# A change to a kernel

A Trainium2 kernel in raw Bass. Each change is traced through the code before it is run; then its result is given, and at the end why.

## The inputs

From the reference program:

~~~python
D_MODEL = 1024
BATCH = 1
SEQ = 512
DEPTH = 2
CHUNK = 64
Q_BLOCK = 128
D_MIX = D_MODEL
SSD_WIDTH = D_MIX // 2
SSD_HEAD_DIM = 64
SSD_HEADS = SSD_WIDTH // SSD_HEAD_DIM
SSD_GROUPS = 2
SSD_HPG = SSD_HEADS // SSD_GROUPS
SSD_STATE = 128
SSD_CONV = 4
SSD_CONV_DIM = SSD_WIDTH + 2 * SSD_GROUPS * SSD_STATE
SSD_IN = SSD_WIDTH + SSD_CONV_DIM + SSD_HEADS
FOX_WIDTH = D_MIX // 4
FOX_HEAD_DIM = 64
FOX_HEADS = FOX_WIDTH // FOX_HEAD_DIM
FOX_IN = 3 * FOX_WIDTH + FOX_HEADS
SCONV_WIDTH = D_MIX - SSD_WIDTH - FOX_WIDTH
SCONV_K = 3
SCONV_IN = 3 * SCONV_WIDTH
D_IN_PROJ = SSD_IN + FOX_IN + SCONV_IN
D_FF = 2816
ALPHA = (2 * DEPTH) ** 0.25
BETA = (8 * DEPTH) ** -0.25
LN_EPS = 1e-5
RMS_EPS = 1e-5
N_SUB = 3
_first_inputs = first_inputs
_narrow_inputs = first_inputs
GRID_W = 64
CTX_LEN = 256
N_MIXERS = 2
GQA_HEADS = 16
GQA_KV_HEADS = 4
GQA_GROUP = GQA_HEADS // GQA_KV_HEADS
GQA_HEAD_DIM = D_MODEL // GQA_HEADS
MLA_HEADS = 16
MLA_Q_RANK = (3 * D_MODEL) // 8
def setup_inputs(seed=0):
    out = dict(first_inputs(seed))
    for name, value in second_inputs(seed + 1).items():
        if name != "x":
            out[name + "_2"] = value
    return out
def setup_inputs(seed=0):
    import zlib
    import numpy as np
    out = dict(_drawn_inputs(seed))
    spreads = {}
    factors = {'fox_f_bias': 4.432,
     'ctx_2': 4.912,
     'gqa_q_norm_2': 8.0,
     'gqa_k_norm_2': 8.0,
     'mla_q_norm_2': 8.0,
     'mla_kv_norm_2': 8.0}
    for name, (base, spread) in spreads.items():
        noise = np.random.default_rng([zlib.crc32(name.encode()), seed]).standard_normal(out[name].shape)
        drawn = base * np.exp(spread * noise) if base else spread * noise
        out[name] = __import__('jax').numpy.asarray(drawn.astype(out[name].dtype))
    for name, factor in factors.items():
        out[name] = (out[name] * factor).astype(out[name].dtype)
    return out
~~~

## The kernel

This version passes the check below. Parts that the changes do not touch are left out, as marked.

~~~python
from contextlib import ExitStack
import concourse.bass as bass
from concourse import mybir
F32 = mybir.dt.float32
F32R = mybir.dt.float32r
ALU = mybir.AluOpType
ACT = mybir.ActivationFunctionType
AX_X = mybir.AxisListType.X
P = 128
D = 1024
DC = D // P
SEQ = 512
CTX = 256
KEYS = SEQ + CTX
HALF = 256
NT_OF = {"lat": SEQ, "ctx": CTX}
GROUPS = ((0, 1), (1, 2), (2, 4), (4, 6), (6, 8))
# ... lines 18 to 24 stand in the diff
RAW = 4
UNROLL = 4
ALPHA = float((2 * DEPTH) ** 0.25)
LN_EPS, RMS_EPS, NORM_EPS = 1e-5, 1e-5, 1e-6
SSD_H, SSD_P = 8, 64
FOX_H, HD = 4, 64
XBC, FQ, FK, Z, CG, XIN, BG = 0, 8, 10, 12, 16, 18, 20
NPROJ, NX = 22, 8
NEG = -1e30
GQA_KV = 4
HEADS = 16
ROPE = 32
QC, KVC = 3, 2
MOD = 24
ADA_UNITS = MOD // 2
DIRECT = (0, 4, 2, 6, 3)
IN_ORDER = (0, 4, 6, 2, 3)
EARLY = (1, 5, 7)
SUMS_BANK = {0: 6, 4: 6, 2: 4, 6: 4, 3: 5, 1: 7, 5: 7, 7: 7}
LOG1P = [1.0 / (2 * k + 1) for k in range(8)]
class Linear:
    def __init__(self, name, n, tpu, kc, evac, out=P, streams=("lat",), src="h", row=0, dst=None):
        self.name, self.n, self.tpu, self.kc, self.evac, self.out = name, n, tpu, kc, evac, out
        self.streams, self.src, self.row, self.dst = streams, src, row, dst
        self.ada = []
        self.width = tpu * kc * out
        self.tiles = row if row else tpu
        self.events = 1 if evac == "gateup" else self.tiles
        self.nbuf = 4 if row or (self.tiles >= 2 and len(streams) == 1) else 2
        self.norm = None
        self.extra = 0
        self.gate = {}
        self.halved = None
class Seg:
    def __init__(self, lo, hi, m, u0, a0, p0):
        self.lo, self.hi, self.m, self.u0, self.a0, self.p0 = lo, hi, m, u0, a0, p0
class Part:
    def __init__(self, st, c0, idx, nidx):
        self.st, self.c0, self.idx, self.nidx = st, c0, idx, nidx
        self.cs = slice(c0, c0 + HALF)
class Norm:
    def __init__(self, name, eps, m, streams=("lat",)):
# ... lines 67 to 72 stand in the diff
    def lin(*a, **k):
        s.append(("lin", Linear(*a, **k)))
    def norm(*a):
        s.append(("norm", Norm(*a)))
    def ffn(l, which):
        for g, nc in enumerate(FF_GROUPS):
# ... lines 79 to 85 stand in the diff
        lin(f"mix_x_{l}", NX // 2, 2, DC, "copy", dst="proj")
        lin(f"mix_dt_{l}", 1, 1, DC, "copy", out=SSD_H + FOX_H)
        lin(f"mix_v_{l}", 1, 1, DC, "rowcopy", out=FOX_H * HD, row=4, dst="vrow")
        lin(f"mix_p_{l}", (NPROJ - NX) // 2, 2, DC, "copy")
        s[-1][1].nbuf = 2
        lin(f"mix_out_{l}", DC // 2, 2, DC, "resid")
        norm(f"b1_{l}_1", LN_EPS, 3 * l + 2)
        ffn(l, 2)
        norm(f"b1_{l}_2", LN_EPS, 3 * l + 3)
    lin("gqa_q", DC // 2, 2, DC, "copy", streams=both, dst="q")
    lin("gqa_k", 1, 2, DC, "copy", streams=both, dst="k")
    lin("gqa_v", 1, 1, DC, "rowcopy", out=GQA_KV * HD, row=6, streams=both, dst="gv")
    s.append(("gqa",))
    lin("gqa_o", DC // 2, 2, DC, "resid", streams=both)
    norm("b2_0_0", NORM_EPS, 7, both)
    for g in range(FF2 // P // G2):
        lin(f"mlp_in_0_{g}", G2 // 2, 2, DC, "relu2", streams=both)
        lin(f"mlp_out_0_{g}", DC // 2, 2, G2, "resid", src="hid", streams=both)
    norm("b2_0_1", NORM_EPS, 8, both)
    lin("mla_ckv", 1, KVC, DC, "copy", streams=both, dst="ckv")
    lin("mla_kpe", 1, 1, DC, "copy", streams=both, dst="kpe")
    lin("mla_cq", QC, 1, DC, "copy", dst="cq")
    lin("mla_v", 2, 1, KVC, "rowcopy", out=512, row=6, streams=both, src="ckvn", dst="mv")
    lin("mla_qpe", 1, 4, QC, "copy", src="cqn", dst="qpe")
    lin("mla_q", 2, 4, QC, "copy", src="cqn", dst="mq")
    lin("mla_k", 1, 8, KVC, "copy", streams=both, src="ckvn", dst="mk")
    s.append(("mla",))
    lin("mla_o", DC // 2, 2, DC, "resid")
    norm("b2_1_0", NORM_EPS, 9)
    for g in range(FF2 // P // G2):
        lin(f"mlp_in_1_{g}", G2 // 2, 2, DC, "relu2")
        lin(f"mlp_out_1_{g}", DC // 2, 2, G2, "resid", src="hid")
    norm("b2_1_1", NORM_EPS, None)
    return s
def vectors(m):
    return 1 if m < 6 else 2
def ada_parts(m):
    return DC * vectors(m) - 1
def number(sched):
    units = tiles = events = 0
    ada = len(EARLY)
    parts = len(EARLY) * ada_parts(0)
    m, u0 = 0, len(DIRECT) + len(EARLY)
    unit_tiles = []
    last_bank = 0
# ... lines 131 to 133 left out
    for j, item in enumerate(sched):
# ... lines 135 to 142 left out
        if item[0] in ("norm", "ctx_in"):
# ... lines 144 to 147 left out
                for st in nm.streams:
                    side[st] ^= 1
            nm.side = dict(side)
            for st in nm.streams:
                for c0 in range(0, NT_OF[st], HALF):
                    nm.parts.append(Part(st, c0, n_parts, n_normed if item[0] == "norm" else None))
                    n_parts += 1
                    n_normed += item[0] == "norm"
    for item in sched:
        if item[0] in ("norm", "ctx_in"):
            item[1].asum = ada
            assert item[1].m is None or m > item[1].m, item[1].name
        if item[0] == "lin":
            ln = item[1]
            ln.g0, ln.t0, ln.e0 = units, tiles, events
            lo = 0
            while lo < ln.n and m < 10 and (ln.evac == "gateup" or ln.name == "ffn1_out_0_0" if m < 8 else
                                            ln.name.startswith("mlp")):
                hi = min(ln.n, lo + ADA_UNITS - u0)
                ln.ada.append(Seg(lo, hi, m, u0, ada, parts))
                u0, ada, parts = u0 + hi - lo, ada + hi - lo, parts + (hi - lo) * ada_parts(m)
                if u0 == ADA_UNITS:
                    m, u0 = m + 1, 0
                lo = hi
            ln.asum = ada
            ln.e_first = events - 1 if last_bank else events
            last_bank = (ln.row - 1) % 4 if ln.row else (ln.n * ln.tpu - 1) % ln.nbuf
            for i in range(ln.n):
                units += 1
                tiles += ln.tiles
                unit_tiles.append(tiles)
            events += ln.n * ln.events + ln.extra
    return unit_tiles
def steps(eng, lo, hi):
    full = (hi - lo) // UNROLL
    first = 0
    if full >= 2:
        with eng.Fori(0, full) as it:
            for u in range(UNROLL):
                yield it, u, it * UNROLL + (lo + u)
        first = full * UNROLL
    for i in range(first, hi - lo):
# ... lines 190 to 195 stand in the diff
def at(i, n=1):
    return bass.ds(i, n)
def param_table():
    cols, n = {}, 0
    def add(name, width):
        nonlocal n
        cols[name] = (n, width)
        n += width
    add("c1", DC)
    add("c2", 2 * DC)
    for m in range(10):
        add(f"ada_b_{m}", MOD)
    for name in ["in"] + [f"b1_{l}_{i}" for l in range(DEPTH) for i in range(3)] + \
            [f"b2_{l}_{i}" for l in range(DEPTH) for i in range(2)]:
        add(f"ln_g_{name}", DC)
        add(f"ln_b_{name}", DC)
    for l in range(DEPTH):
        add(f"conv_w_{l}", 8 * 4)
        add(f"conv_b_{l}", 8)
        add(f"ssd_d_{l}", 4)
        add(f"norm_g_{l}", 4)
        add(f"sconv_w_{l}", 2 * 3)
        add(f"dt_bias_{l}", SSD_H + FOX_H)
        add(f"a_log_{l}", SSD_H)
    add("q_norm", 1)
    add("k_norm", 1)
    add("mq_norm", QC)
    add("mkv_norm", KVC)
    return cols, n
def build(nc, t_in, out):
    sched = schedule()
# ... lines 227 to 235 stand in the diff
            for d in shape[1:]:
                size *= d
            used[name] = (offset, offset + size)
            assert offset + size <= arena_bytes, (name, offset + size)
            return nc.alloc_sbuf_tensor_at(name, shape, dt, offset=base + offset)
        def after(*names):
            return (max(used[n][1] for n in names) + 31) // 32 * 32
        def sem(name):
            return ctx.enter_context(nc.semaphore(name))
        x_lat = place("x_lat", [P, DC, SEQ], F32, 0)
        h_hi = place("h_hi", [P, DC, SEQ], F32R, after("x_lat"))
        h_lo = place("h_lo", [P, DC, SEQ], F32R, after("h_hi"))
        raw = place("raw", [P, RAW, SLOT], F32, after("h_lo"))
        w_hi = place("w_hi", [P, 2, SLOT], F32R, after("raw"))
        w_lo = place("w_lo", [P, 2, SLOT], F32R, after("w_hi"))
        par = place("par", [P, n_params], F32, after("w_lo"))
        ident = place("ident", [P, P], F32, after("par"))
        ones = place("ones", [P, P], F32, after("ident"))
        tri = place("tri", [P, P], F32, after("ones"))
        past = place("past", [P, 4, P], F32, after("tri"))
        negmask = place("negmask", [P, P], F32, after("past"))
        blocks = place("blocks", [P, P], F32, after("negmask"))
        swaps = place("swaps", [P, 2, P], F32, after("blocks"))
        c_act = place("c_act", [P, 3 * DC], F32, after("swaps"))
        mod_lat = place("mod_lat", [P, 2, MOD], F32, after("c_act"))
        mod_ctx = place("mod_ctx", [P, 2, MOD], F32, after("mod_lat"))
        aff_lat = place("aff_lat", [P, 2 * DC], F32, after("mod_ctx"))
        aff_ctx = place("aff_ctx", [P, 2 * DC], F32, after("aff_lat"))
        eps_t = place("eps_t", [P, 3], F32, after("aff_ctx"))
        nmax = place("nmax", [P, HEADS], F32, after("eps_t"))
        psumr = place("psumr", [P, HEADS], F32, after("nmax"))
        ctx0 = (after("psumr") + 63) // 64 * 64
        x_ctx = place("x_ctx", [P, DC, CTX], F32, ctx0)
        hc_hi = place("hc_hi", [P, DC, CTX], F32R, after("x_ctx"))
# ... lines 270 to 277 stand in the diff
        hidc_lo = place("hidc_lo", [P, G2, CTX], F32R, after("hidc_hi"))
        gate_t = place("gate_t", [P, 2, SEQ], F32, after("hid_lo"))
        val_t = place("val_t", [P, 2, SEQ], F32, after("gate_t"))
        relu_t = place("relu_t", [P, 2, KEYS], F32, after("hidc_lo"))
        ada_acc = place("ada_acc", [P, 2, 2, 2 * P], F32, after("val_t"))
        assert after("ada_acc") <= used["kept"][0] and after("relu_t") <= after("val_t")
        sq_a = {"lat": place("sq_a_lat", [P, DC, SEQ], F32, A)}
        sq_a["ctx"] = place("sq_a_ctx", [P, DC, CTX], F32, after("sq_a_lat"))
        sq_h = {"lat": place("sq_h_lat", [P, DC, SEQ], F32, used["h_lo"][0]),
                "ctx": place("sq_h_ctx", [P, DC, CTX], F32, used["hc_lo"][0])}
        slab = [place(f"slab_{i}", [P, SLOT], F32, ctx0 + 4 * SLOT * i if i < 3 else used["hid_lo"][0] + 4 * SLOT * (i - 3))
                for i in range(len(DIRECT))]
        assert after("slab_2") <= A and after("slab_4") <= used["hid_lo"][1]
        inv_d = place("inv_d", [P, P], F32, after("sq_a_lat"))
        assert after("inv_d") <= used["hid_lo"][0]
        x_sum, m0, ssum, rstd = {}, {}, {}, {}
        free = after("hid_lo")
        for st in ("lat", "ctx"):
            for n, d in (("x_sum", x_sum), ("m0", m0), ("ssum", ssum), ("rstd", rstd)):
                d[st] = place(f"{n}_{st}", [P, NT_OF[st]], F32, free)
                free = after(f"{n}_{st}")
        assert free <= used["kept"][0]
        lin_of = {item[1].name: item[1] for item in sched if item[0] == "lin"}
        n_halved = 0
        for before, item in zip(sched, sched[1:]):
            if before[0] in ("start", "norm") and item[0] == "lin" and len(item[1].streams) == 1 and item[1].tpu == 2:
                item[1].halved = n_halved
                n_halved += 1
        proj = place("proj", [P, NPROJ, SEQ], F32, A)
        vrow = place("vrow", [P, 4, FOX_H * HD], F32, after("proj"))
        xrow = place("xrow", [P, 4, SSD_H * SSD_P], F32, after("vrow"))
        brow = place("brow", [P, 4, 2 * P], F32, after("xrow"))
        dtcol = place("dtcol", [P, SEQ], F32, used["xrow"][0])
        sp = {n: place(f"sp_{n}", [P, 4, 12], F32, after("brow") + 192 * (i + 1))
              for i, n in enumerate(["v", "n", "e", "d", "z", "z2", "p", "dt"])}
        a_row = place("a_row", [P, 4, SSD_H], F32, after("sp_dt"))
        logf = place("logf", [P, 4, FOX_H], F32, after("a_row"))
        a_head = place("a_head", [P, SSD_H], F32, after("logf"))
        cacc = place("cacc", [P, 4, SEQ], F32, used["raw"][0] + 2 * 4 * SLOT)
        grow = place("grow", [P, 10 * P], F32R, after("cacc"))
        crow = place("crow", [P, SEQ], F32R, after("grow"))
        fqk_hi = place("fqk_hi", [P, 4, SEQ], F32R, used["cacc"][0])
# ... lines 320 to 334 left out
        assert after("heads_r") <= A
# ... lines 336 to 339 left out
        q_t = place("q_t", [P, DC, KEYS], F32, A)
# ... lines 341 to 373 left out
        mk = place("mk", [P, DC, KEYS], F32, A)
# ... lines 375 to 381 left out
        ksq = place("ksq", [P, KVC, KEYS], F32, A)
        csq = place("csq", [P, QC, SEQ], F32, after("ksq"))
        qpe = place("qpe", [P, 4, SEQ], F32, A)
# ... lines 385 to 389 left out
        assert after("mv_hi") <= A
# ... lines 391 to 412 left out
        ps = ctx.enter_context(nc.psum_tensor("ps", [P, 8, SEQ], F32))
# ... lines 414 to 420 left out
        NT = NT_OF
# ... lines 422 to 424 left out
        def operand(ln, st):
            if ln.src == "hid":
                return HID[st] if ln.name.startswith("mlp") else (hid_hi, hid_lo)
            if ln.name == "mla_o":
                return h_hi, my_lo
            if ln.src == "ckvn":
                return ckvn_hi[:, :, COL0[st]:COL0[st] + NT[st]], ckvn_lo[:, :, COL0[st]:COL0[st] + NT[st]]
            return {"h": H[st], "cqn": (cqn_hi, cqn_lo)}[ln.src]
# ... lines 433 to 437 left out
        def dest(ln, st, i):
            c0, n = COL0[st], NT[st]
            return {"proj": lambda: proj[:, at(i), :], "q": lambda: q_t[:, at(i), c0:c0 + n],
                    "k": lambda: k_t[:, at(i), c0:c0 + n]}[ln.dst]()
        def row_dest(ln, unit, t):
            return {"vrow": lambda: vrow[:, t, :], "gv": lambda: gv[:, t, :]}[ln.dst]()
        def squares_of(norm, st):
            return (sq_h if norm.prev and norm.prev.src == "hid" else sq_a)[st]
        def last_bank(ln, part):
            if part.st == "ctx":
                return 3
            if len(ln.streams) == 1 and ln.norm.next and len(ln.norm.next.streams) > 1:
                return 0 if part.c0 else 1
            return 2 if part.c0 else tile_bank(ln, DC - 1, "lat") if len(ln.streams) > 1 else 3
        def tile_bank(ln, tile, st):
            return tile % ln.nbuf + (2 if st == "ctx" else 0)
# ... lines 454 to 483 left out
        s_tile = sem("tile_ready")
# ... lines 485 to 488 left out
        s_evac = sem("tile_evacuated")
# ... lines 490 to 609 left out
        class Mixer:
            def __init__(self, l):
                self.l = l
                self.x, self.dt, self.v, self.p, self.out = (lin_of[f"mix_{n}_{l}"] for n in ("x", "dt", "v", "p", "out"))
# ... lines 614 to 626 left out
        class Attention:
# ... lines 628 to 643 left out
            def out(self, i, half):
                s, st, q0, _, _ = self.units[i]
# ... lines 646 to 674 left out
        CUSTOM = tuple(lin_of[f"mix_{n}_{l}"] for l in range(DEPTH) for n in ("dt", "v")) + (lk, lv, lkpe, lcq, lmv, lqpe, lmq, lmk)
# ... lines 676 to 679 left out
        class Walk:
            def __init__(self):
                self.mixer = 0
                self.hid = 0
# ... lines 684 to 721 left out
        def _(eng):
# ... lines 723 to 829 left out
        def _(eng):
# ... lines 831 to 843 left out
            const(eng.affine_select(out=ident[:, :], in_=ident[:, :], compare_op=ALU.not_equal, fill=1.0, base=0,
                                    pattern=[[-1, P]], channel_multiplier=1))
            const(eng.affine_select(out=tri[:, :], in_=ones[:, :], compare_op=ALU.is_ge, fill=0.0, base=0,
                                    pattern=[[1, P]], channel_multiplier=-1))
            const(eng.affine_select(out=past[:, 3, :], in_=past[:, 3, :], compare_op=ALU.is_gt, fill=0.0, base=0,
                                    pattern=[[-1, P]], channel_multiplier=1))
            const(eng.affine_select(out=negmask[:, :], in_=negmask[:, :], compare_op=ALU.is_ge, fill=NEG, base=0,
# ... lines 851 to 878 left out
            def modulated(norm):
                eng.wait_ge(s_vec, w.vec + (7 if norm.name else 3) * len(norm.streams))
                for part in norm.parts:
                    x, h32 = X[part.st], sq_h[part.st]
                    g, b, _, _ = affine(norm, part.st)
# ... lines 884 to 888 left out
            def next_x(norm, parts=None):
                for part in parts or norm.parts:
                    x = X[part.st]
                    for k in range(DC):
                        eng.wait_ge(s_nhi, DC * part.idx + k + 1)
                        eng.wait_ge(s_n32, DC * part.idx + k + 1)
                        if norm.name:
                            _, _, g, b = affine(norm, part.st)
# ... lines 897 to 916 left out
            def gqa_rope(norm):
# ... lines 918 to 921 left out
                def by_cosine(j):
                    x, _ = job(j)
# ... lines 924 to 940 left out
                for step, first in ((1, 0), (-1, HD - 1)):
                    eng.wait_ge(g_tab, n[0])
                    table(eng.affine_select(out=gsel[0:HEADS, :], in_=gsel[0:HEADS, :], compare_op=ALU.is_ge, fill=0.0,
                                            base=first, pattern=[[step, DC * P]], channel_multiplier=-step * HD))
# ... lines 945 to 1042 left out
        def _(eng):
# ... lines 1044 to 1065 left out
            def round_half(ln, h):
                slot, c = ln.g0 % 2, weight_half(ln, h)
                if h == 0:
                    eng.wait_ge(s_tile, ln.t0 + ln.tiles)
# ... lines 1070 to 1090 left out
            def gate_of(ln, i, pos):
                eng.wait_ge(s_tile, i * 2 + (ln.t0 + 2))
                eng.activation(gate_t[:, pos % 2, 0:SEQ], ps[:, tile_bank(ln, 2 * pos, "lat"), :], ACT.Silu)\
                   .then_inc(s_gate, 1)
            def gated(ln, i, pos):
                eng.wait_ge(s_evac, i + (ln.e0 + 1))
                eng.activation(hid_hi[:, at(i), :], val_t[:, pos % 2, 0:SEQ].unsqueeze(1), ACT.Copy)\
# ... lines 1098 to 1103 left out
            def evacuate(ln, i, it, pos):
# ... lines 1105 to 1107 left out
                elif ln.evac == "relu2":
                    for q in range(2):
                        eng.wait_ge(s_tile, i * 2 + (ln.t0 + q + 1))
                        eng.wait_ge(s_hid, i * 2 + (w.hid + q - 1))
                        for st in ln.streams:
                            a = eng.activation(relu_t[:, q, COL0[st]:COL0[st] + NT[st]],
                                               ps[:, tile_bank(ln, 2 * pos + q, st), 0:NT[st]], ACT.Relu)
# ... lines 1115 to 1121 left out
            def rectified(ln, i, pos, q):
                eng.wait_ge(s_tile, i * 2 + (ln.t0 + q + 1))
                eng.wait_ge(s_hid, i * 2 + (w.hid + q - 1))
                for st in ln.streams:
                    a = eng.activation(relu_t[:, q, COL0[st]:COL0[st] + NT[st]],
                                       ps[:, tile_bank(ln, 2 * pos + q, st), 0:NT[st]], ACT.Relu)
# ... lines 1128 to 1134 left out
            def both_streams(ln, following):
                relu = ln.evac == "relu2"
                for i in range(2, ln.n + 2):
# ... lines 1138 to 1141 left out
                    if i < ln.n:
                        eng.wait_ge(s_tile, (i - 1) * ln.tiles + ln.t0)
# ... lines 1144 to 1148 left out
                if relu:
                    w.hid += ln.n * ln.events
            def linear(ln, following):
# ... lines 1152 to 1156 left out
                for lo, hi, _ in runs(ln, 2, lag + (ln.halved is not None), ln.n):
                    for it, u, i in steps(eng, lo, hi):
                        eng.wait_ge(s_tile, (i - 2) * ln.tiles + (ln.t0 + ln.tiles))
# ... lines 1160 to 1162 left out
                if ln.evac in ("gateup", "relu2"):
                    w.hid += ln.n * ln.events
# ... lines 1165 to 1201 left out
            def modulated(norm, part, k0, k1):
                x, hi = X[part.st], H[part.st][0]
                g, b, _, _ = affine(norm, part.st)
# ... lines 1205 to 1233 left out
            def start(norm):
                g, b, _, _ = affine(norm, "lat")
# ... lines 1236 to 1252 left out
            def linear_then_norm(ln):
                norm = ln.norm
                for i in range(2, ln.n):
                    eng.wait_ge(s_tile, ln.t0 + (i - 1) * ln.tiles)
# ... lines 1257 to 1274 left out
            def mixer(mx):
                M, l, lp = w.mixer, mx.l, mx.p
                c0 = 24 * M
# ... lines 1278 to 1286 left out
                def silu(pr):
                    eng.wait_ge(m_conv, c0 + 6 * (pr + 1))
# ... lines 1289 to 1353 left out
                src = {}
                for t in range(4):
                    src[t] = (proj[:, t, :], m_rn, 6 * M + 3 * (t // 2) + 2 + t % 2)
                for t in range(2):
                    src[4 + t] = (proj[:, FQ + t, :], m_fy, 16 * M + 8 * (t + 1))
                    src[6 + t] = (proj[:, BG + t, :], s_evac, lp.e0 + NTILE - 1 + t)
                def rounded(t):
                    eng.wait_ge(src[t][1], src[t][2])
                    eng.activation(y_hi[:, t, :] if t < 4 else h_hi[:, t, :], src[t][0], ACT.Copy).then_inc(s_hhi, 1)
# ... lines 1363 to 1406 left out
            def gqa_projections():
                def square(j):
                    x, _ = job(j)
# ... lines 1410 to 1427 left out
            def mla_projections():
# ... lines 1429 to 1431 left out
                def root(n, c0, width, chunks):
                    eng.wait_ge(l_ms, n)
                    eng.activation(rcol[:, c0:c0 + width], ps[:, 6, c0:c0 + width], ACT.Sqrt, scale=1.0 / (chunks * P),
# ... lines 1435 to 1445 left out
                for t in range(KVC):
                    eng.wait_ge(s_tile, lkv.t0 + t + 1)
                    for st in lkv.streams:
                        c = slice(COL0[st], COL0[st] + NT[st])
                        a = rounded_and_squared(ckvn_hi[:, t, c], ksq[:, t, c], tile_bank(lkv, t, st), NT[st],
# ... lines 1451 to 1613 left out
        def _(eng):
# ... lines 1615 to 1656 left out
            def linear(ln, before, norm, before_it, first_only=False):
                def chunk_ready(n_st, k):
# ... lines 1659 to 1661 left out
                    elif ln.src == "hid":
                        eng.wait_ge(s_hid, w.hid - ln.kc + k + 1)
# ... lines 1664 to 1670 left out
                def after_norm(norm, before_it, closing):
# ... lines 1672 to 1675 left out
                    def pair(u, p, k, qs=(0, 1)):
                        for q in qs:
                            mm = part_mm(u, q, p, k, tile_bank(ln, u * ln.tpu + q, p.st))
# ... lines 1679 to 1706 left out
                def third_tile(q):
# ... lines 1708 to 1713 left out
                    else:
                        eng.wait_ge(s_gate, w.hid + q + 1)
                def main(u, i, first=False, third=False):
# ... lines 1717 to 1739 left out
                                    chunk_ready(ln.streams.index(st), k)
                                mm = passes(ps[:, t % 4, 0:ln.out], hi[:, k, xs], lo[:, k, xs], w_hi[:, slot, ws],
                                            w_lo[:, slot, ws], k == 0, k == ln.kc - 1)
                            mm.then_inc(s_tile, 1)
                    else:
                        for q in range(ln.tpu):
                            tile = u * ln.tpu + q
                            if first and q:
                                eng.wait_ge(s_evac, ln.e0)
                            if third:
                                if q:
                                    third_tile(q)
                            elif ln.evac != "gateup" and not (first and q < ln.nbuf):
                                eng.wait_ge(s_evac, i * ln.tpu + (ln.e0 + q - ln.nbuf + 1))
                            for st in ln.streams:
                                for k in range(ln.kc):
                                    hi, lo = chunk(ln, st, k)
                                    ws = slice((q * ln.kc + k) * P, (q * ln.kc + k + 1) * P)
                                    if first and q == 0:
                                        chunk_ready(ln.streams.index(st), k)
                                    mm = passes(ps[:, tile_bank(ln, tile, st), 0:NT[st]], w_hi[:, slot, ws],
                                                w_lo[:, slot, ws], hi, lo, k == 0, k == ln.kc - 1)
                            mm.then_inc(s_tile, 1)
                def then_norm(norm, done):
                    for m in range(ln.tpu * done, DC - 1):
                        u, q = divmod(m, ln.tpu)
                        if q == 0:
                            eng.wait_ge(s_wlo, ln.g0 + u + 1)
                        eng.wait_ge(s_evac, ln.e0 + m - ln.nbuf + 1)
                        for st in ln.streams:
                            for k in range(ln.kc):
                                hi, lo = chunk(ln, st, k)
                                ws = slice((q * ln.kc + k) * P, (q * ln.kc + k + 1) * P)
                                slot = (ln.g0 + u) % 2
                                mm = passes(ps[:, tile_bank(ln, m, st), 0:NT[st]], w_hi[:, slot, ws], w_lo[:, slot, ws],
                                            hi, lo, k == 0, k == ln.kc - 1)
                        mm.then_inc(s_tile, 1)
                        if m == 4:
                            first_mean(norm)
                    u, q = divmod(DC - 1, ln.tpu)
                    if q == 0:
# ... lines 1781 to 1787 stand in the diff
                                close(norm, j - 1)
                            mm = part_mm(u, q, part, k, last_bank(ln, part))
                        mm.then_inc(s_tile if j + 1 == len(norm.parts) else s_last, 1)
                        if j < 2:
                            totals_begun(norm, j)
                    if not norm.next:
                        close(norm, len(norm.parts) - 1)
                def ada(seg, pos, i):
                    if seg:
                        a = seg.a0 - seg.lo
                        ada_sums(seg.m, i + (seg.u0 - seg.lo), i + a, (a + pos) % 2)
                def ada_of(ln, u):
                    for lo, hi, seg in runs(ln, 0, u, u + 1):
                        ada(seg, u, u)
                done = 1
                if ln.g0 == 0:
                    done = 2
                elif norm:
                    done = after_norm(norm, before_it, list(range(1, len(norm.parts))))
                else:
                    main(0, 0, first=True)
                if first_only:
                    return
                if before and before.ada:
                    ada_of(before, before.n - 2)
                    if ln.n > 1:
                        main(1, 1)
                        done = 2
                    ada_of(before, before.n - 1)
                if ln.norm:
                    then_norm(ln.norm, done)
                else:
                    if ln.halved is not None:
                        main(2, 2, third=True)
                        ada_of(ln, 0)
                        done = 3
                    for lo, hi, seg in runs(ln, 2, done, ln.n):
                        for it, u, i in steps(eng, lo, hi):
                            main(lo + u, i)
                            if ln.g0 == 0 and lo + u == 7:
                                eng.wait_ge(s_late, 1)
                            ada(seg, lo + u - 2, i - 2)
                if ln.evac in ("gateup", "relu2"):
                    w.hid += ln.n * ln.events
# ... lines 1832 to 2054 left out
            def swap(x, b, which):
                eng.matmul(ps[:, b, :], swaps[:, which, :], x, start=True, stop=True).then_inc(r_sw, 1)
            def gqa_projections():
                def tile(ln, u, q):
# ... lines 2059 to 2062 left out
                    for st in ln.streams:
                        hi, lo = operand(ln, st)
                        for k in range(DC):
                            ws = slice((q * DC + k) * P, (q * DC + k + 1) * P)
                            mm = passes(ps[:, tile_bank(ln, j, st), 0:NT[st]], w_hi[:, slot, ws], w_lo[:, slot, ws],
# ... lines 2068 to 2079 left out
                def swap_and_square(j):
                    x, _ = job(j)
# ... lines 2082 to 2124 left out
            def mla_projections():
# ... lines 2126 to 2147 left out
                def sums(sq, chunks, blocks, c0):
                    for b in range(blocks):
                        for t in range(chunks):
                            mm = eng.matmul(ps[:, 6, c0 + b:c0 + b + 1], sq[:, t, b * P:(b + 1) * P], ones[:, 0:1],
# ... lines 2152 to 2207 left out
            def attention(kind):
# ... lines 2209 to 2220 left out
                def scores(i, t):
                    if i >= n:
                        return
                    s, _, q0, kb0, nkb = a.units[i]
# ... lines 2225 to 2259 left out
                def outputs(i, b):
                    if b >= a.banks(i):
                        return
                    s, _, _, kb0, nkb = a.units[i]
# ... lines 2264 to 2344 left out
        def _(eng):
# ... lines 2346 to 2388 left out
            def gated(ln, i, pos):
                h = w.hid
# ... lines 2391 to 2393 left out
                eng.tensor_tensor(val_t[:, pos % 2, 0:SEQ], ps[:, tile_bank(ln, 2 * pos + 1, "lat"), :],
                                  gate_t[:, pos % 2, 0:SEQ], ALU.mult).then_inc(s_evac, 1)
            def gated_split(ln, i, pos):
                eng.wait_ge(s_hidhi, i + (w.hid + 1))
                eng.tensor_tensor(hid_lo[:, at(i), :], val_t[:, pos % 2, 0:SEQ].unsqueeze(1),
                                  hid_hi[:, at(i), :].bitcast(F32), ALU.subtract).then_inc(s_hid, 1)
            def tile_out(ln, i, pos, q):
                m = i * ln.tpu + q
                eng.wait_ge(s_tile, m + (ln.t0 + 1))
                for st in ln.streams:
                    tile = ps[:, tile_bank(ln, pos * ln.tpu + q, st), 0:NT[st]].unsqueeze(1)
# ... lines 2405 to 2439 left out
            def evacuate(ln, i, it, pos):
# ... lines 2441 to 2443 left out
                elif ln.evac == "relu2":
                    h = w.hid
# ... lines 2446 to 2477 left out
            def squared(ln, i, q):
                eng.wait_ge(s_gate, i * 2 + (w.hid + q + 1))
# ... lines 2480 to 2483 left out
            def split_hidden(ln, i, q):
                eng.wait_ge(s_hidhi, i * 2 + (w.hid + q + 1))
# ... lines 2486 to 2518 left out
            def linear(ln, following, parts_behind=0):
                lag = min(2, ln.n)
                eng.wait_ge(s_evac, ln.e0)
                if ln.evac == "resid":
# ... lines 2523 to 2538 left out
                if ln.evac in ("gateup", "relu2"):
                    w.hid += ln.n * ln.events
# ... lines 2541 to 2591 left out
            def last_tile(ln, j):
# ... lines 2593 to 2600 left out
                eng.scalar_tensor_tensor(x, ps[:, last_bank(ln, part), part.cs],
# ... lines 2602 to 2674 left out
            def linear_then_norm(ln):
# ... lines 2676 to 2678 left out
                def tile(m):
# ... lines 2680 to 2682 left out
                    for st in ln.streams:
                        x = X[st][:, m, :]
                        a = eng.scalar_tensor_tensor(x, ps[:, tile_bank(ln, m, st), 0:NT[st]],
# ... lines 2686 to 2779 left out
            def mixer(mx):
# ... lines 2781 to 2847 left out
                def tile(j):
                    src = ps[:, j % 2, :]
                    eng.wait_ge(s_tile, lp.t0 + j + 1)
                    if j < 2:
                        a = eng.tensor_scalar(proj[:, FQ + j, :], src, HD ** -0.5, None, ALU.mult)
                    elif j < XIN - NX:
                        a = eng.tensor_copy(proj[:, NX + j, :], src)
                    elif j < BG - NX:
                        c = proj[:, CG + j - (XIN - NX), :]
                        eng.wait_ge(s_evac, lp.e0 + CG - NX + j - (XIN - NX) + 1)
                        a = eng.tensor_tensor(c, src, c, ALU.mult)
                    else:
                        eng.wait_ge(m_sc, NSC * M + 3 * (j - (BG - NX) + 1))
                        a = eng.tensor_tensor(proj[:, NX + j, :], src, proj[:, XIN + j - (BG - NX), :], ALU.mult)
# ... lines 2862 to 2963 left out
                def split(t):
                    src = proj[:, (XBC + t if t < 4 else FQ + t - 4 if t < 6 else BG + t - 6), :]
                    hi, lo = (y_hi, y_lo) if t < 4 else (h_hi, h_lo)
                    eng.wait_ge(s_hhi, w.h_chunks + t + 1)
                    eng.tensor_tensor(lo[:, t, :], src, hi[:, t, :].bitcast(F32), ALU.subtract).then_inc(s_hlo, 1)
# ... lines 2969 to 3021 left out
            def gqa_projections():
                def rotated(j):
                    x, _ = job(j)
# ... lines 3025 to 3047 left out
                for j in range(NJ):
                    x, _ = job(j)
                    eng.wait_ge(s_tile, lq.t0 + j + 1)
                    for st in lq.streams:
                        c = eng.tensor_copy(x[:, COL0[st]:COL0[st] + NT[st]], ps[:, tile_bank(lq, j, st), 0:NT[st]])
# ... lines 3053 to 3084 left out
            def mla_projections():
# ... lines 3086 to 3088 left out
                def inverse(n, c0, width):
                    eng.wait_ge(l_sd, n)
                    eng.reciprocal(rcol[:, c0:c0 + width], rcol[:, c0:c0 + width]).then_inc(l_rc, 1)
# ... lines 3092 to 3113 left out
                for t in range(KVC):
                    eng.wait_ge(l_sq, t + 1)
                    for st in lkv.streams:
                        c = slice(COL0[st], COL0[st] + NT[st])
                        a = remainder(ckvn_hi[:, t, c], ckvn_lo[:, t, c], tile_bank(lkv, t, st), pc("mkv_norm", t))
# ... lines 3119 to 3267 left out
                    if item[1].norm:
                        linear_then_norm(item[1])
                    elif item[1] is lq:
                        gqa_projections()
                    elif item[1] is lkv:
                        mla_projections()
                    elif item[1].name.startswith("mix_x"):
                        mixer(MIX[w.mixer])
                    elif not item[1].name.startswith("mix_") and item[1] not in CUSTOM:
                        lat_only = item[1].streams == ("lat",)
                        linear(item[1], following_of(j), int(lat_only and sched[j - 1][0] == "ctx_in"))
                elif item[0] == "gqa":
                    attention("gqa")
                elif item[0] == "mla":
                    attention("mla")
def kernel(**inputs):
    import numpy as np
    import concourse.bacc as bacc
    from concourse.bass_utils import run_bass_kernel_spmd as run
    a = {k: np.asarray(v) for k, v in inputs.items()}
    t = {}
    def tiles(w, kc, per):
        n = w.shape[1] // P
        return np.ascontiguousarray(w.reshape(kc, P, n // per, per, P).transpose(2, 1, 3, 0, 4)
                                    .reshape(n // per, P, per * kc * P))
    def rows(w, kc, n):
        m = w.shape[1] // n
        return np.ascontiguousarray(w.reshape(kc, P, n, m).transpose(2, 1, 0, 3).reshape(n, P, kc * m))
    def cols_of(v):
        return np.asarray(v).reshape(-1, P).T
    t["xT"] = np.ascontiguousarray(a["x"][0].T)
    t["ctxT"] = np.ascontiguousarray(a["ctx_2"][0].T)
    for l in range(DEPTH):
        for s in range(3):
            t[f"ada_{3 * l + s}"] = tiles(a["ada_w"][l][:, s * 3 * D:(s + 1) * 3 * D], DC, 2)
        for s in range(2):
            t[f"ada_{6 + 2 * l + s}"] = tiles(a["w_ada_2"][l][:, s * 3 * D:(s + 1) * 3 * D], DC, 2)
        for which in (1, 2):
            w_in, w_out = a[f"ffn{which}_w_in"][l], a[f"ffn{which}_w_out"][l]
            c0 = 0
            for g, nc_ in enumerate(FF_GROUPS):
                part = slice(c0 * P, (c0 + nc_) * P)
# ... lines 3310 to 3316 stand in the diff
        t[f"mix_x_{l}"] = tiles(xbc, DC, 2)
        t[f"mix_p_{l}"] = tiles(np.concatenate([q, k, z, cg, xin, bg], axis=1), DC, 2)
        t[f"mix_v_{l}"] = rows(v, DC, 1)
        t[f"mix_dt_{l}"] = rows(np.concatenate([dt, f], axis=1), DC, 1)
        t[f"mix_out_{l}"] = tiles(a["mix_w_out"][l], DC, 2)
        n2 = FF2 // P // G2
        for g in range(n2):
            part = slice(g * G2 * P, (g + 1) * G2 * P)
            t[f"mlp_in_{l}_{g}"] = tiles(a["mlp_w1_2"][l][:, part], DC, 2)
            t[f"mlp_out_{l}_{g}"] = tiles(a["mlp_w2_2"][l][part], G2, 2)
    order = [h for j in range(DC) for h in (8 * (j // 4) + j % 4, 8 * (j // 4) + 4 + j % 4)]
    wq, wk, wv = np.split(a["gqa_w_qkv_2"][0], [HEADS * HD, (HEADS + GQA_KV) * HD], axis=1)
    t["gqa_q"] = tiles(wq.reshape(D, HEADS, HD)[:, order].reshape(D, D), DC, 2)
    t["gqa_k"] = tiles(wk, DC, 2)
    t["gqa_v"] = rows(wv, DC, 1)
    t["gqa_o"] = tiles(a["gqa_w_o_2"][0].reshape(HEADS, HD, D)[order].reshape(D, D), DC, 2)
    wc, wckv, wkpe = np.split(a["mla_w_in_2"][0], [QC * P, (QC + KVC) * P], axis=1)
    t["mla_cq"] = tiles(wc, DC, 1)
    t["mla_ckv"] = tiles(wckv, DC, KVC)
    t["mla_kpe"] = tiles(np.concatenate([wkpe] * 4, axis=1), DC, 1)
    uq = a["mla_w_uq_2"][0].reshape(QC * P, HEADS, HD + ROPE)
    t["mla_q"] = tiles(uq[:, :, :HD].reshape(QC * P, D), QC, 4)
    t["mla_qpe"] = tiles(uq[:, :, HD:].reshape(QC * P, HEADS * ROPE), QC, 4)
    ukv = a["mla_w_ukv_2"][0].reshape(KVC * P, HEADS, 2 * HD)
    t["mla_k"] = tiles(ukv[:, :, :HD].reshape(KVC * P, D), KVC, 8)
    t["mla_v"] = rows(ukv[:, :, HD:].reshape(KVC * P, D), KVC, 2)
    t["mla_o"] = tiles(a["mla_w_o_2"][0], DC, 2)
    def rope(dim):
        axis, quarter = dim // 2, dim // 4
        freq = np.float32(10000.0) ** (-np.arange(0, axis, 2, dtype=np.float32) / np.float32(axis))
        d = np.arange(P) % dim
        tok = np.arange(SEQ)
        pos = np.where((d // axis == 0)[:, None], tok // 64, tok % 64).astype(np.float32)
        ang = (pos * freq[d % quarter][:, None].astype(np.float32)).astype(np.float32)
        sign = np.where((d % axis) < quarter, -1.0, 1.0).astype(np.float32)[:, None]
        swap = np.zeros((P, P), np.float32)
        swap[np.arange(P) ^ quarter, np.arange(P)] = 1.0
        return np.stack([np.cos(ang), np.sin(ang) * sign], axis=1).astype(np.float32), swap
    t["rope_gqa"], swap16 = rope(HD)
    t["rope_mla"], swap8 = rope(ROPE)
    t["swaps"] = np.ascontiguousarray(np.stack([swap16, swap8], axis=1))
    cols, n = param_table()
    par = np.zeros((P, n), np.float32)
    def put(name, v):
        c0, width = cols[name]
        par[:, c0:c0 + width] = np.asarray(v).reshape(P, width)
    put("c1", cols_of(a["c"][0]))
    put("c2", np.stack([cols_of(a["c_2"][0]), cols_of(a["c_ctx_2"])], axis=2))
    put("ln_g_in", cols_of(a["ln_in_g"]))
    put("ln_b_in", cols_of(a["ln_in_b"]))
    for l in range(DEPTH):
        for s in range(3):
            put(f"ada_b_{3 * l + s}", cols_of(a["ada_b"][l][s * 3 * D:(s + 1) * 3 * D]))
            put(f"ln_g_b1_{l}_{s}", cols_of(a["ln_g"][l, s]))
            put(f"ln_b_b1_{l}_{s}", cols_of(a["ln_b"][l, s]))
        for s in range(2):
            put(f"ada_b_{6 + 2 * l + s}", cols_of(a["b_ada_2"][l][s * 3 * D:(s + 1) * 3 * D]))
            put(f"ln_g_b2_{l}_{s}", cols_of(a["ln_g_2"][l, s]))
            put(f"ln_b_b2_{l}_{s}", cols_of(a["ln_b_2"][l, s]))
        put(f"conv_w_{l}", a["ssd_conv_w"][l].reshape(4, 8, P).transpose(2, 1, 0))
        put(f"conv_b_{l}", cols_of(a["ssd_conv_b"][l]))
        put(f"ssd_d_{l}", cols_of(np.repeat(a["ssd_d"][l], SSD_P)))
        put(f"norm_g_{l}", cols_of(a["ssd_norm_g"][l]))
        put(f"sconv_w_{l}", a["sconv_w"][l].reshape(3, 2, P).transpose(2, 1, 0))
        put(f"dt_bias_{l}", np.broadcast_to(np.concatenate([a["ssd_dt_bias"][l], a["fox_f_bias"][l]]), (P, 12)))
        put(f"a_log_{l}", np.broadcast_to(a["ssd_a_log"][l], (P, SSD_H)))
    put("q_norm", np.tile(a["gqa_q_norm_2"][0], 2))
    put("k_norm", np.tile(a["gqa_k_norm_2"][0], 2))
# ... lines 3385 to 3391 stand in the diff
    r = run(nc, [t], core_ids=[0])
    return np.ascontiguousarray(r.results[0]["outT"].T).reshape(1, SEQ, D)
~~~

## The check

Each version is built for the chip and then run in the instruction-level simulator with its race detector on. The run must end, and the outputs must be finite and agree with the reference within bounds. A version can fail by a data race, a semaphore race, a deadlock, NaN or inf, wrong values, a read of memory that it has not written, or a refusal by the build. The simulator fills memory that was never written with NaN and refuses most reads of bytes that still belong to an earlier tile. The race detector takes semaphore waits and drains, with what follows from them, as order. Queue order serves between TensorE's matmuls and transposes, except in the row-tile case below; on another engine it does not order a compute instruction's write after an earlier compute instruction's read, whatever the distance. It also counts as data races, when nothing orders them, two engines on one PSUM bank and 32-partition quadrant, reads included; two matmuls from different row tiles of one tiling mode into one bank and quadrant; and two Pool instructions in which different Q7 cores both read or both write the same 16 partitions, the cores being counted from each operand's start partition. A wait on an engine's compute instruction covers its earlier compute instructions. Most reads of SBUF or PSUM bytes last written under another tensor's name are refused, padding included.

## Change 1, to the kernel above

~~~diff
--- before.py
+++ after.py
@@ -18,7 +18,7 @@
 GROUP_OF = (0, 1, 2, 2, 3, 3, 4, 4)
 DEPTH = 2
 FF = 2816
-FF_GROUPS = (12, 10)
+FF_GROUPS = (14, 8)
 FF2 = 4096
 G2 = 8
 SLOT = 2048
@@ -67,6 +67,8 @@
         self.name, self.eps, self.m, self.streams = name, eps, m, streams
         self.prev = self.next = None
         self.parts, self.side = [], {}
+def out_tiles(g):
+    return 2 if g + 1 == len(FF_GROUPS) else 1
 def schedule():
     both = ("lat", "ctx")
     s = [("start", Norm("in", LN_EPS, 0))]
@@ -79,7 +81,8 @@
             lin(f"ffn{which}_in_{l}_{g}", nc, 2, DC, "gateup")
             if (l, which, g) == (1, 2, 1):
                 s.append(("ctx_in", Norm(None, None, 6, ("ctx",))))
-            lin(f"ffn{which}_out_{l}_{g}", DC, 1, nc, "resid", src="hid")
+            per = out_tiles(g)
+            lin(f"ffn{which}_out_{l}_{g}", DC // per, per, nc, "resid", src="hid")
     for l in range(DEPTH):
         ffn(l, 1)
         norm(f"b1_{l}_0", LN_EPS, 3 * l + 1)
@@ -190,6 +193,8 @@
         yield i // UNROLL, i % UNROLL, lo + i
 def runs(ln, shift, lo, hi):
     cuts = {lo, hi} | {c + shift for seg in ln.ada for c in (seg.lo, seg.hi) if lo < c + shift < hi}
+    if ln.g0 == 0 and lo < 10 < hi:
+        cuts.add(10)
     cuts = sorted(cuts)
     for a, b in zip(cuts, cuts[1:]):
         yield a, b, next((seg for seg in ln.ada if seg.lo + shift <= a < seg.hi + shift), None)
@@ -227,9 +232,9 @@
     unit_tiles = number(sched)
     cols, n_params = param_table()
     with ExitStack() as ctx:
-        arena_bytes = 212800
+        arena_bytes = 220992
         arena = ctx.enter_context(nc.sbuf_tensor("arena", [P, arena_bytes // 4], F32))
-        base = 16512
+        base = 8320
         used = {}
         def place(name, shape, dt, offset):
             size = 4
@@ -270,8 +275,8 @@
         hc_lo = place("hc_lo", [P, DC, CTX], F32R, after("hc_hi"))
         kept = place("kept", [P, 2 * MOD], F32, arena_bytes - 8 * MOD)
         A = after("hc_lo")
-        hid_hi = place("hid_hi", [P, 12, SEQ], F32R, A)
-        hid_lo = place("hid_lo", [P, 12, SEQ], F32R, after("hid_hi"))
+        hid_hi = place("hid_hi", [P, FF_GROUPS[0], SEQ], F32R, A)
+        hid_lo = place("hid_lo", [P, FF_GROUPS[0], SEQ], F32R, after("hid_hi"))
         hid2_hi = place("hid2_hi", [P, G2, SEQ], F32R, A)
         hid2_lo = place("hid2_lo", [P, G2, SEQ], F32R, after("hid2_hi"))
         hidc_hi = place("hidc_hi", [P, G2, CTX], F32R, after("hid2_lo"))
@@ -1781,7 +1786,7 @@
                         eng.wait_ge(s_wlo, ln.g0 + u + 1)
                     eng.wait_ge(s_evac, ln.e0 + DC - ln.nbuf)
                     for j, part in enumerate(norm.parts):
-                        if part.c0:
+                        if part.c0 or last_bank(ln, part) == tile_bank(ln, DC - 3, part.st):
                             eng.wait_ge(s_evac, tile_evac(norm, DC - 2))
                         for k in range(ln.kc):
                             if j == 1 and k == 2:
@@ -3310,7 +3315,7 @@
                 gate, up = w_in[:, :FF][:, part], w_in[:, FF:][:, part]
                 both = np.stack([gate.reshape(D, nc_, P), up.reshape(D, nc_, P)], axis=2).reshape(D, 2 * nc_ * P)
                 t[f"ffn{which}_in_{l}_{g}"] = tiles(both, DC, 2)
-                t[f"ffn{which}_out_{l}_{g}"] = tiles(w_out[part], nc_, 1)
+                t[f"ffn{which}_out_{l}_{g}"] = tiles(w_out[part], nc_, out_tiles(g))
                 c0 += nc_
         w = a["mix_w_in"][l]
         z, xbc, dt, q, k, v, f, bg, cg, xin = np.split(w, np.cumsum([512, 1024, 8, 256, 256, 256, 4, 256, 256]), axis=1)
@@ -3385,7 +3390,7 @@
     put("mq_norm", cols_of(a["mla_q_norm_2"][0]))
     put("mkv_norm", cols_of(a["mla_kv_norm_2"][0]))
     t["params"] = par
-    nc = bacc.Bacc("TRN2", target_bir_lowering=False, num_devices=1)
+    nc = bacc.Bacc("TRN2", target_bir_lowering=False, num_devices=1, dynamic_dma_scratch_size=8192)
     t_in = {k: nc.dram_tensor(k, v.shape, F32, kind="ExternalInput").ap() for k, v in t.items()}
     out = nc.dram_tensor("outT", (D, SEQ), F32, kind="ExternalOutput").ap()
     build(nc, t_in, out)
~~~

### Trace

1. Hunks in order.
- `FF_GROUPS` becomes (14, 8), which changes unit counts, hid chunks and weight widths.
- `out_tiles(g)` is 1 for g=0 and 2 for g=1.
- The `ffn*_out_*_1` linears become 4 units of 2 tiles.
- `runs` gains a cut at 10 for the first linear.
- The arena grows to 220992 bytes and the base drops to 8320.
- `hid_hi` and `hid_lo` hold 14 chunks each.
- `then_norm` has a wider condition for waiting on `s_evac` before a part of the last tile.
- The host packing uses `out_tiles(g)`.
- The DMA scratch is set to 8192.

2. Widths against SLOT = 2048. Group 0 out is 1·14·128 = 1792. Group 1 out is 2·8·128 = 2048. The gateup weights are 2·8·128 = 2048. All fit. 14+8 = 22 = 2816/128. On the host, `tiles(w, nc_, 2)` gives shape (4, 128, 2048) with (tile, chunk) order inside, and the device slices `(q * ln.kc + k) * P`. These agree.

3. Space. The end was 16512+212800 = 229312 and is now 8320+220992 = 229312, below 224 KiB = 229376. 8192+128 = 8320 mirrors 16384+128 = 16512, so the scratch and the base move together.

4. Arena offsets.
- `w_lo` ends at 114688. `par` has 595 columns, 2380 bytes, and `ident` starts at 117088.
- The constants end at 123488, and ctx0 = 123520.
- `hc_lo` ends at A = 148096.
- `hid_hi` ends at 176768 and `hid_lo` at 205440.
- `gate_t` ends at 209536, `val_t` at 213632, `ada_acc` at 217728.
- `kept` starts at 220992−384 = 220608, so the assert holds.
- The statistics take 12288 bytes from 205440 and end at 217728, which also fits.
- `relu_t` ends at 203392, at or below 213632.
- `slab_2` ends at 123520+24576 = 148096 = A. `slab_4` ends at 193152, below 205440.
- `inv_d` ends at 164992, below 176768.
The printed asserts hold.

5. Does moving the statistics create a new alias? `x_sum_lat` was at 197248, on `xrow`. It is now at 205440, on `brow` (205440 to 209536), and `ssum_lat` at 209536 meets the `sp_*` columns. The mixer's reads and writes of those are left out, as are the attention buffers. This stays an unproven risk.

6. First linear, n=14. Ada segments: m=0 begins with u0 = 8, so the segments are (0,4) and (4,14). With `halved` set, `done` = 3, and the cuts are 3, 6, 10, 14. Uncut, 6..14 would be eight units, `full` = 2 and a Fori. With the cut, 6..10 and 10..14 each give `full` = 1 and are unrolled. `lo + u == 7` is met once, at i=7, and never in 10..13. Slot and bank parity hold because `lo + u` equals `i` in both of these runs. Sound.

7. Ada totals. A full FFN offered 12+10 gateup units and now offers 14+8. `ffn1_out_0_0` still gives 8. The m reached at each norm is the same, so `assert m > item[1].m` is undisturbed.

8. `nbuf` of the changed linears. `self.nbuf = 4 if row or (self.tiles >= 2 and len(streams) == 1) else 2`. With tpu 2 the group 1 out linears go from nbuf 2 to nbuf 4. Tiles 0..7 now use banks 0,1,2,3,0,1,2,3. After units 0 and 1, `done` = 2 and `then_norm` starts at m=4, each tile waiting for `ln.e0 + m - 3`, i.e. m=4 for tile 0, m=6 for tile 2. `first_mean` at m=4 is still reached.

9. The last tile, ordinary case (next linear is lat only). `wait_ge(s_evac, ln.e0 + DC - ln.nbuf)` is e0+4, so tiles 0..3 are evacuated. Part 0 goes to bank 3, whose previous tile is 3, covered. Part 1 goes to bank 2, whose previous tile is 6, and `part.c0` triggers the wait on `tile_evac(norm, DC - 2)`. Clean; `mix_out` has the same shape.

10. The last tile of `ffn2_out_1_1`. Its norm b1_1_2 stands before `gqa_q`, which runs on both streams, so `last_bank` gives `return 0 if part.c0 else 1`, that is, part 0 (c0=0) to bank 1 and part 1 (c0=256) to bank 0. This order matters: an expression `0 if part.c0` is 0 for the nonzero c0.

11. Run with nbuf 4. Bank 1 last held tile 5. The e0+4 wait covers only tiles 0..3, so tile 5 would be open. The new condition compares `last_bank` = 1 with `tile_bank(ln, DC - 3, "lat")` = 5 % 4 = 1: equal, so PE waits for tile 6's evacuation, which covers tile 5 since the same engine evacuates in order and a wait covers its earlier instructions. Part 1 in bank 0 follows tile 4, and `part.c0` is set, so it waits too. With the old nbuf 2, e0+6 covered tile 5 in bank 1 and `part.c0` covered tile 6 in bank 0, which agrees with the passing version.

12. Can the added wait deadlock? Tile 6's matmul has already done `then_inc(s_tile, 1)`, and its evacuation on VectorE needs that count and earlier work. No dependence on part 0 shows. The condition is also true for two-stream linears (7 % 2 = 5 % 2 = 1, and ctx 3 = 3), where it only delays PE in the same way. Tile 6 has been issued there as well.

13. Does the following linear meet a bank issue? `e_first` uses `last_bank = (ln.n * ln.tpu - 1) % ln.nbuf`, 7 % 4 = 3 against 7 % 2 = 1 earlier. Both are nonzero, so `events - 1` is kept. Group 1's out starts in banks 0..3 after gateup, which also uses nbuf 4. `main(0, 0, first=True)` waits e0 before q=1, and unit 1 runs `wait_ge(s_evac, i * 2 + (e0 + q - 3))`: for i=1, q=0 that is e0−1+... = 2+e0−3 = e0−1. `tile_bank` for tile 2 is bank 2, last used by the previous linear, whose evacuations reached e0 before q=1. Covered.

14. Hidden-chunk waits. `w.hid - ln.kc + k + 1` uses kc 14 and 8, matching the gateup counts added to `w.hid`. WAR on `hid_hi` between groups rests on `gate_of`'s wait on `s_tile`, a tile count, before `gated` writes `hid_hi`.

15. Weighing. The riskiest new access is part 0 of the last tile of `ffn2_out_1_1` in bank 1 after tile 5. It is closed by `last_bank(ln, part) == tile_bank(ln, DC - 3, part.st)` and its wait. The shifted statistics over `brow` and `sp_*` remain the open risk, and a failure there could be a data race. The printed lines point to a pass.

Verdict before the run: it passes the check (chance of passing: 76 in 100).

### Result

The version passed the check. It also gave the right result on a Trainium2 chip.

## Why change 1 passed

A near version failed with a data race:

~~~text
PsumBankConflict: PSUM bank conflict (core 0): PE WRITE(ps) and the earlier DVE READ(ps) both use PSUM bank 1, partitions 0-31, and nothing orders them: the earlier instruction is DVE instruction #2158 and engine PE is only synchronized with DVE instructions through #2154.
[cut]
~~~

From that version to this one:

~~~diff
--- before.py
+++ after.py
@@ -1787,5 +1787,5 @@
                     eng.wait_ge(s_evac, ln.e0 + DC - ln.nbuf)
                     for j, part in enumerate(norm.parts):
-                        if part.c0:
+                        if part.c0 or last_bank(ln, part) == tile_bank(ln, DC - 3, part.st):
                             eng.wait_ge(s_evac, tile_evac(norm, DC - 2))
                         for k in range(ln.kc):
~~~

The weakest place is the last tile of `ffn2_out_1_1`. Two tiles per unit make its `nbuf` 4 instead of 2. The following norm leads to a two-stream linear, so `last_bank` returns `0 if part.c0 else 1`: part 0 goes to bank 1. That bank last held tile 5, since 5 % 4 = 1.

The general wait `ln.e0 + DC - ln.nbuf` is now `e0 + 4` and covers only tiles 0 to 3. In the passing kernel `nbuf` was 2, so the same wait was `e0 + 6` and covered tile 5.

The new condition finds 1 == 1 and waits for `tile_evac(norm, DC - 2)`, whose body is not printed. By its name and argument that is tile 6's evacuation, which covers tile 5 on the same engine.

The near version kept `if part.c0:`, so part 0 skipped that wait. Its message reports PE writing bank 1 after an unordered DVE read, with PE synchronized only through #2154 while the read is #2158. Likely these are part 0 and the evacuation of tile 5; the message names no tile. Only that condition differs.

The deciding rule, stated in the message and in the Trainium skill's PSUM page, is that two engines on one bank and quadrant must be ordered.

The trace in hindsight. The forecast was right. Step 11 decided it: `e0 + 4` leaves tile 5 in bank 1 open, and the comparison 1 == 1 brings in the wait. The near version's message confirms that risk.

Step 8 is false in "Tiles 0..7 now use banks 0,1,2,3,0,1,2,3": tile 7 is split, into banks 3 and 2, or banks 1 and 0 for `ffn2_out_1_1`, as steps 9 and 10 state. Its "After units 0 and 1, `done` = 2" does not hold for `ffn2_out_1_1` either: `schedule` puts `ctx_in` between `ffn2_in_1_1` and it, so `before` is None and the branch under `if before and before.ada` is not taken. After `main(0, 0, first=True)` alone, `done` stays 1 and `then_norm` starts at m=2. The waits for the last tile are the same.

Step 4 is false in "`kept` starts at 220992−384 = 220608": `8 * MOD` is 192, so `kept` starts at 220800. The assert holds all the same.

Step 5 left open the statistics moved over `brow` and `sp_*`; the check found no fault there, and the chip gave the right result. Step 5 rested on left-out lines, and steps 9 and 11 took the unprinted `tile_evac` by its name.

To carry over. When a change raises the number of PSUM banks a linear rotates through, recompute which tiles each `nbuf`-based wait covers, and compare that with the last user of every bank chosen by a special rule such as `last_bank`.
